# A change to a kernel

A Trainium2 kernel in raw Bass. Each change is traced through the code before it is run; then its result is given, and at the end why.

## The inputs

From the reference program:

~~~python
D_MODEL = 1024
BATCH = 1
SEQ = 512
DEPTH = 1
HEAD_DIM = 64
A_HEADS = 8
A_Q_RANK = 256
A_V_LATENT = 128
IDX_HEADS = 8
IDX_DIM = 64
B_HEADS = 8
D_FF = 2816
MAX_TOPK = 256
Q_BLOCK = 128
ROPE_THETA = 10000.0
EPS = 1e-6
A_WIDTH = A_HEADS * HEAD_DIM
B_WIDTH = B_HEADS * HEAD_DIM
IN_SPLITS = (A_Q_RANK, HEAD_DIM, A_V_LATENT, IDX_DIM, IDX_HEADS,
             B_WIDTH, B_WIDTH, B_WIDTH, D_MODEL, D_MODEL)
IN_COLS = sum(IN_SPLITS)
CHUNK = 64
D_MIX = D_MODEL
M_HEADS = 4
M_WIDTH = D_MIX // 2
M_HEAD_DIM = M_WIDTH // M_HEADS
CONV_WIDTH = 4
A_HEADS_2 = 4
A_WIDTH_2 = D_MIX - M_WIDTH
A_HEAD_DIM = A_WIDTH_2 // A_HEADS_2
A_QK_DIM = A_HEAD_DIM // 2
IN_SIZES = (2 * M_WIDTH, M_WIDTH, M_WIDTH, M_HEADS, M_HEADS, A_WIDTH_2, A_WIDTH_2, A_WIDTH_2)
IN_COLS_2 = sum(IN_SIZES)
IN_SPLITS_2 = tuple(int(s) for s in np.cumsum(IN_SIZES)[:-1])
N_GROUPS = 4
EXPERTS_PER_GROUP = 8
N_EXPERTS = N_GROUPS * EXPERTS_PER_GROUP
TOP_K = 2
D_EXPERT = D_MODEL // 2
def setup_inputs(seed=0):
    out = dict(first_inputs(seed))
    for name, value in second_inputs(seed + 1).items():
        if name != "x":
            out[name + "_2"] = value
    return out
def setup_inputs(seed=0):
    import zlib
    import numpy as np
    out = dict(_drawn_inputs(seed))
    spreads = {}
    factors = {'g_cq': 3.033,
     'g_q_a': 5.344,
     'g_k_a': 6.546,
     'g_ffn2': 3.176,
     'norm1_w_2': 2.833,
     'b_igate_2': 64.0,
     'conv_b_2': 37.592,
     'm_norm_w_2': 40.44,
     'q_norm_w_2': 5.538,
     'k_norm_w_2': 5.764,
     'lambda_k1_2': 64.0,
     'a_norm_w_2': 33.112,
     'b_group_2': 29.056,
     'b_expert_2': 39.336,
     'norm2_w_2': 8.0}
    for name, (base, spread) in spreads.items():
        noise = np.random.default_rng([zlib.crc32(name.encode()), seed]).standard_normal(out[name].shape)
        drawn = base * np.exp(spread * noise) if base else spread * noise
        out[name] = __import__('jax').numpy.asarray(drawn.astype(out[name].dtype))
    for name, factor in factors.items():
        out[name] = (out[name] * factor).astype(out[name].dtype)
    return out
~~~

## The kernel

This version passes the check below. Parts that the changes do not touch are left out, as marked.

~~~python
import collections
import contextlib
import functools
import itertools
import numpy as np
import concourse.bass as bass
from concourse import mybir
F32 = mybir.dt.float32
F32R = mybir.dt.float32r
I32 = mybir.dt.int32
ALU = mybir.AluOpType
ACT = mybir.ActivationFunctionType
AX = mybir.AxisListType
NEG = -1.0e30
REPL = -3.0e38
EPS = 1e-6
CAP = 1024
NSTAGE, NSPLIT, AHEAD = 5, 4, 2
# ... lines 19 to 26 stand in the diff
    at = 0
    for name, n in [("g_ffn1", 8), ("g_mix", 8), ("g_cq", 2), ("g_q_a", 1), ("g_k_a", 1), ("g_ffn2", 8),
                    ("norm1", 8), ("conv_w", 32), ("conv_b", 8), ("m_norm", 1), ("q_norm", 1), ("k_norm", 1),
                    ("a_norm", 1), ("bi", 1), ("bf", 1), ("lq1", 1), ("lq2", 1), ("lk1", 1), ("lk2", 1),
                    ("inv_freq", 1), ("sgn", 1), ("norm2", 8), ("b_r", 1), ("eps", 1), ("one", 1)]:
# ... lines 32 to 35 left out
MATS = ["ident", "ones", "blk64", "perm", "tru"]
RMATS = ["ntri", "nones", "mstrict", "mpos", "dmask", "tru"]
# ... lines 38 to 54 left out
NLATE = 108
# ... lines 56 to 73 left out
        self.t, self.before, self.at = t, before, at
class Ring:
    def __init__(self, tiles):
        self.slots = collections.deque([t, None, n] for n, t in enumerate(tiles))
    def take(self, until):
        t, before, at = self.slots.popleft()
# ... lines 80 to 83 left out
        self.t, self.until, self.turn = tiles, [None] * len(tiles), 0
    def take(self, until, n=None):
        if n is None:
            n = self.turn = (self.turn + 1) % len(self.t)
        before, self.until[n] = self.until[n], until
# ... lines 89 to 91 left out
class Counts:
# ... lines 93 to 95 left out
        self.sems, self.n, self.at, self.real, self.engine = {}, {}, {}, False, None
# ... lines 97 to 100 left out
    def did(self, stream, *key, by=1):
        name = stream if by == 16 else self.OWN.get(stream, self.engine)
        n = self.n[name] = self.n.get(name, 0) + by
        if not self.real:
            assert (stream,) + key not in self.at, (stream, key)
            self.at[(stream,) + key] = name, n
        assert self.at[(stream,) + key] == (name, n)
        return self.sem(name), by
    def after(self, stream, *key):
        if not self.real:
            return None, 1
        name, n = self.at[(stream,) + key]
        return self.sem(name), n
class Nothing:
    def then_inc(self, sem, by):
        return self
# ... lines 117 to 119 left out
    def wait_ge(self, sem, value):
        if self.e is not None and self.passed.get(id(sem), 0) < value:
            self.passed[id(sem)] = value
            self.e.wait_ge(sem, value)
    def matmul(self, *a, **k):
        return self.e.matmul(*a, **k) if self.e is not None else Nothing()
# ... lines 126 to 145 left out
    def max(self, *a, **k):
        return self.e.max(*a, **k) if self.e is not None else Nothing()
# ... lines 148 to 151 left out
    def dma_start(self, *a, **k):
        return self.e.dma_start(*a, **k) if self.e is not None else Nothing()
# ... lines 154 to 159 left out
def build(nc, A, out):
    with contextlib.ExitStack() as ctx:
        counts = Counts(nc, ctx)
        did, after = counts.did, counts.after
        place = [(nc.sbuf_base + 63) // 64 * 64]
        names = [0]
        def sb(shape, dt=F32, name="t"):
            names[0] += 1
            size = int(np.prod(shape[1:])) * 4
            t = nc.alloc_sbuf_tensor_at(f"{name}_{names[0]}", shape, dt, offset=place[0])
            place[0] += (size + 63) // 64 * 64
            assert place[0] <= nc.sbuf_usable_end, (name, place[0], nc.sbuf_usable_end)
            return t
        def pair(shape, name="t"):
            return sb(shape, F32R, name + "H"), sb(shape, F32R, name + "L")
        def twice(size, name):
            at = place[0]
            t = sb([128, size], F32, name)
            return t, nc.alloc_sbuf_tensor_at(name + "L", [128, size], F32R, offset=at)
        def ring(n, shape, name):
            return Ring([sb(shape, F32, name) for _ in range(n)])
        banks = Banks([ctx.enter_context(nc.psum_tensor(f"bank{i}", [128, 512], F32)) for i in range(8)])
        x_place = place[0]
        xT = sb([128, 8, 512], F32, "xT")
        h = pair([128, 8, 512], "h")
        stage = [twice(CAP, f"stage{i}") for i in range(NSTAGE)]
        wH_place = place[0]
        wH = [sb([128, CAP], F32R, f"wH{i}") for i in range(NSPLIT)]
        cols = sb([128, NCOLS], F32, "cols")
        mats = sb([128, len(MATS), 128], F32, "mats")
        rmats = sb([128, len(RMATS), 128], F32R, "rmats")
# ... lines 191 to 202 stand in the diff
        ang, nn = [nc.alloc_sbuf_tensor_at(n, [128, 512], F32, offset=top_end - 18432 + 2048 * k) for k, n in enumerate(("ang", "nn"))]
        posi = nc.alloc_sbuf_tensor_at("posi", [128, 512], I32, offset=top_end - 14336)
        h_rows = nc.dram_tensor("token_rows", (512, 1024), F32).ap()
        gate_d = nc.dram_tensor("gates", (16, 128, 512), F32).ap()
        def col(name, k=0):
            at = COLS[name][0] + k
            return cols[:, at:at + 1]
        def mat(name):
            return mats[:, MATS.index(name), :]
        def wcols(name, c0, n, k0=0, K=8):
            v = A[name].rearrange("(k p) n -> p k n", p=128)
            return v[:, k0:k0 + K, c0:c0 + n]
        stages, highs = Ring(stage), Ring(wH)
        units = []
        ahead = [AHEAD]
        def unit(parts, k, n, until, whole=False):
# ... lines 219 to 231 left out
        def dense(steps, key, parts, K, act, until, ready=None, n=None):
# ... lines 233 to 237 left out
        def rows(steps, name, part, n, act, until, kk, b4=None):
# ... lines 239 to 270 left out
        def barrier(steps, *events):
            steps.append(Step("barrier", events=events))
# ... lines 273 to 318 left out
        REG = [(0, 0, 0), (1, 0, 512), (2, 0, 1024), (1, 384, 896)]
        PARTS = ((0, 0, 512), (1, 512, 512), (2, 1024, 256))
        def mixer1():
# ... lines 322 to 332 left out
            mark2 = place[0]
# ... lines 334 to 338 left out
            mark3 = place[0]
# ... lines 340 to 440 left out
            def turn_p(p):
                i, _, hh = jobs[2 * p]
# ... lines 443 to 445 left out
            def expand(grp):
                i, g, _ = jobs[4 * grp]
# ... lines 448 to 719 left out
            for m in range(8):
# ... lines 721 to 724 left out
                if m == 1:
                    second = steps.pop()
                    add(Step("dense_pair", pair=(first, second)))
                    add(Step("add_x", key=("mix1", 0), bank=first.bank, m=0, by=None, ready=("mm", "wo", 0)))
                    operand(steps, "g_ffn2", 0, ("x", "mix1", 0))
                add(Step("add_x", key=("mix1", m), bank=b, m=m, by=None, ready=("mm", "wo", m)))
                operand(steps, "g_ffn2", m, ("x", "mix1", m))
            return steps, M
        def mixer2():
            steps = []
            add = steps.append
            M = Unit()
            place[0] = mark0
            M.hm = hm = pair([128, 4, 512], "hm")
            at = place[0]
# ... lines 740 to 752 stand in the diff
            M.raw, cv = sb([128, 515], F32, "raw"), ring(2, [128, 512], "cv")
            M.mq, M.mk = [pair([128, 512], "mq") for _ in range(2)], [pair([128, 512], "mk") for _ in range(2)]
            sos, M.em = ring(2, [128, 512], "so"), sb([128, 512], F32, "em")
            M.sel = sb([128, 4], F32R, "sel")
            assert place[0] <= top_end
# ... lines 758 to 765 left out
            def conv_split(m):
                hd, dst, scale = m % 4, (M.mq if m < 4 else M.mk)[m % 2], 1.0 if m < 4 else float(128 ** -0.5)
# ... lines 768 to 782 left out
            def chunk(hd, which):
                name, dst, scale = (("q_norm", M.aq, 0.125), ("k_norm", M.ak, 1.0))[which]
                t = dst[hd % 2]
                c = chunks[hd, which] = Chunk(("aqk", hd, which), proj[hd, which], "blk64", name, (t[0][:, :], t[1][:, :]), tiles, scale,
                                              held=[("mm", "lg", 4 * hd - 5)] if hd >= 2 else [], times="norm1")
# ... lines 788 to 1042 left out
            evict()
            fill()
            values(3)
            fill()
# ... lines 1047 to 1056 stand in the diff
                    operand(steps, "norm2", m - 1, ("x", "mix2", m - 1))
            evict()
            operand(steps, "norm2", 7, ("x", "mix2", 7))
            assert outs[0] == 8
            return steps, M
        NGR = 3
        def moe():
# ... lines 1064 to 1074 stand in the diff
            M.R["tf"], M.R["ei"] = sb([128, NB + NX], F32, "tf"), sb([128, NX + 1], F32, "eif")
# ... lines 1076 to 1082 stand in the diff
                             e8=[8], d8=[8], c8=[8], j8=[8], J=[8, 64]).items():
                M.R[k] = sb([128] + s, F32, k)
            both = sb([128, 256], F32, "em32")
            M.R["em"], M.R["a32"] = both[:, 0:128].rearrange("p (a n) -> p a n", n=32), both[:, 128:256].rearrange("p (a n) -> p a n", n=32)
            M.R["over"] = both[:, 0:224].rearrange("p (a n) -> p a n", n=7)
# ... lines 1088 to 1090 left out
            assert place[0] <= rows_at + 4096 * NGR, place[0] - rows_at
            b = dense(steps, ("router",), wcols("w_r", 0, 128), 8, h, ("lgT",), "norm")
            steps[-1].gain = "norm2"
# ... lines 1094 to 1103 left out
            place[0] = x_place
            M.sg, M.hF = [[sb([128, 4 * BLK], F32, name) for _ in range(2)] for name in ("sgT", "hF")]
            M.yo = pair([128, 1024], "yo")
            M.gu = [sb([128, 512], F32, "guS") for _ in range(2)]
            assert place[0] <= x_place + 16384
            place[0] = rows_at
            M.xg = ring(NGR, [128, 1024], "xg")
            for slot in M.xg.slots:
                slot[1] = ("ei",)
            M.xF2 = sb([128, 2, 8, BLK], F32, "xF")
# ... lines 1114 to 1129 stand in the diff
                large.slots[k][1] = [e for e in dict.fromkeys(untils) if e]
            def weights(src, k, n, until):
                u = Unit()
                u.i, u.parts, u.size, u.ahead, u.inner, u.whole = len(units), [(0, src)], k * n, ahead[0], False, True
                u.raw = large.take([until])
                u.raw.at = "B%d" % u.raw.at
                u.F = u.raw.t[:, :].rearrange("p (k n) -> p k n", k=k)
                units.append(u)
# ... lines 1138 to 1141 left out
                add(Step("fetch", n=n, xg=xg[n]))
            def turn_x(n):
                add(Step("turn_x", n=n, xg=xg[n], bank=banks.take(("xT", n), 2)))
# ... lines 1145 to 1150 stand in the diff
                    if name == "w_down_2":
                        w = A[name].rearrange("e (p k) n -> e p k n", p=128)[bass.ds(reg, 1), :, 2 * c:2 * c + 2, :]
                    else:
                        w = A[name].rearrange("e (c p k) n -> e c p k n", c=2, p=128)[bass.ds(reg, 1), c]
# ... lines 1155 to 1232 left out
        mix2, M2 = mixer2()
        experts, M3 = moe()
        R = M3.R
        xF, hF, yo, xt, ei = M3.xF, M3.hF, M3.yo, M3.xt, M3.ei
# ... lines 1237 to 1240 left out
        def pe_program(pe):
# ... lines 1242 to 1331 left out
            def mixer1_stage(steps, M):
                for s in steps:
# ... lines 1334 to 1391 left out
                    elif s.kind == "b1":
                        pe.wait_ge(*after("kb_zero", n % 2))
                        pe.wait_ge(*after("qk", n // 2, 1))
                        for j in range(4):
                            bk, off, _ = REG[j]
# ... lines 1397 to 1402 left out
                    elif s.kind == "b2":
                        pe.wait_ge(*after("sp", n))
                        for j in range(4):
                            bk, off, _ = REG[j]
# ... lines 1407 to 1436 left out
            def mixer2_stage(steps, M):
                for s in steps:
# ... lines 1439 to 1475 left out
                    elif s.kind == "head_scores":
                        k = n % 2
                        pe.wait_ge(*after("conv", 4 + n))
                        for j in range(4):
                            bk, off, _ = REG[j]
# ... lines 1481 to 1525 left out
                    elif s.kind == "dvalues":
# ... lines 1527 to 1532 left out
                        t.then_inc(*did("mm", "dval", n))
# ... lines 1534 to 1537 left out
            def expert_steps(steps):
                for s in steps:
# ... lines 1540 to 1576 left out
                    elif s.kind == "spread":
                        pe.wait_ge(*after("onehot", n))
                        K = 128 if n < NB else BLK
                        for i, use in s.places:
                            c, tt = i // 4, i % 4
# ... lines 1582 to 1592 left out
            def moe_stage(steps, M):
                for s in steps:
# ... lines 1595 to 1597 left out
                    elif s.kind == "factors":
                        pe.wait_ge(*after("acc", "norm2", 7))
# ... lines 1600 to 1602 left out
                        t.then_inc(*did("mm", "factors"))
# ... lines 1604 to 1609 left out
                    elif s.kind == "turn_xT":
# ... lines 1611 to 1613 left out
                        t.then_inc(*did("mm", "xt", n, q))
                    elif s.kind == "choose":
# ... lines 1616 to 1624 left out
                        for tt in range(4):
                            t = pe.matmul(s.bank2.t[:, 0:32], rones[:, :], M.a32r[:, tt, :], start=tt == 0, stop=tt == 3)
                        t.then_inc(*did("mm", "counts"))
                    elif s.kind == "first":
                        pe.wait_ge(*after("first",))
                        for n in range(4):
                            for i in range(2):
                                pe.wait_ge(*after("xt", n, i))
                        for c in range(2):
# ... lines 1634 to 1640 stand in the diff
                        pe.wait_ge(*after("tables_in",))
                        free(s.bank)
                        for k in range(8):
# ... lines 1644 to 1670 left out
        def act_program(act):
# ... lines 1672 to 1679 left out
            def round_weights(u):
                act.wait_ge(*after("land%d" % u.raw.at, u.i))
                free(u.high)
                act.activation(u.high.t[:, 0:u.size], u.raw.t[0][:, 0:u.size], ACT.Copy).then_inc(*did("w_hi", u.i))
# ... lines 1684 to 1694 left out
            def norm(s):
# ... lines 1696 to 1700 left out
                act.activation(rn[:, :], s.bank.t[:, :], ACT.Ln, bias=col("eps"), scale=1.0 / 1024).then_inc(*did("nln", g))
                act.wait_ge(*after("nln", g))
                act.activation(rn[:, :], rn[:, :], ACT.Exp, scale=-0.5).then_inc(*did("nr", g))
            def operand(s):
                act.wait_ge(*after(*s.ready))
                act.activation(h[0][:, s.k, :], xT[:, s.k, :], ACT.Copy, scale=col(s.gain, s.k)).then_inc(*did("hh", s.gain, s.k))
            def square(s):
                act.wait_ge(*after(*s.ready))
                if s.k == 0:
                    act.activation(acc[:, :], xT[:, 0, :], ACT.Square).then_inc(*did("acc0", s.gain))
                else:
                    if s.k > 2:
                        act.wait_ge(*after("acc", s.gain, s.k - 2))
                    act.activation(xsq[s.k % 2][:, :], xT[:, s.k, :], ACT.Square).then_inc(*did("sq", s.gain, s.k))
            def rsqrt(bank, r, D, ln, done):
                table("log_exp")
                act.activation(r, bank, ACT.Ln, bias=col("eps"), scale=1.0 / D).then_inc(*did(*ln))
                act.wait_ge(*after(*ln))
                act.activation(r, r, ACT.Exp, scale=-0.5).then_inc(*did(*done))
            def chunk_copy(s):
                y, key = s.y.t, s.key
                if not s.times:
                    act.wait_ge(*after("mm", *key))
                    free(s.y)
                    act.activation(y[:, :], s.bank.t[:, :], ACT.Copy).then_inc(*did("cy", *key))
# ... lines 1726 to 1733 left out
            def chunk_turn(s):
# ... lines 1735 to 1740 left out
                act.activation(s.out[0], s.y.t[:, :], ACT.Copy, scale=s.scale).then_inc(*did("chi", *s.key))
            def split_rows(s):
# ... lines 1743 to 1745 left out
                for tt in range(4):
                    act.activation(s.out[0][:, tt, :], s.banks[tt].t[:, :], ACT.Copy, scale=rcol[:, tt, 0:1]).then_inc(*did("hi_" + name, tt))
# ... lines 1748 to 1908 left out
            def mixer2_stage(steps, M):
                for s in steps:
# ... lines 1911 to 1975 left out
                    elif s.kind == "head_exp_g":
# ... lines 1977 to 1979 left out
                        for j in range(3):
                            o, N = REG[j][2], 512 - 128 * j
                            act.activation(M.D[:, o + 128:o + N], s.bG.t[:, 128 * j + 128:512], ACT.Exp, bias=M.gcol[:, j, n:n + 1], scale=-1.0).then_inc(*did("mdg", n, j))
                    elif s.kind == "head_split":
# ... lines 1984 to 1986 left out
                        act.activation(M.S[0][:, :], M.D[:, :], ACT.Copy).then_inc(*did("msh", n))
# ... lines 1988 to 1996 left out
                    elif s.kind == "head_inv":
# ... lines 1998 to 2000 left out
                        act.activation(a[:, :], a[:, :], ACT.Exp, scale=-1.0).then_inc(*did("minv", n))
# ... lines 2002 to 2009 left out
                    elif s.kind == "head_out":
                        act.wait_ge(*after("hg", n))
                        act.activation(M.hm[0][:, n, :], s.s.y.t[:, :], ACT.Copy).then_inc(*did("hmh", n))
# ... lines 2013 to 2023 left out
                    elif s.kind == "turn_a":
                        hd, i = n // 4, n % 4
                        act.wait_ge(*after("mm", "turn_a", n))
                        if hd:
                            act.wait_ge(*after("mm", "dval", hd - 1))
                        act.activation(M.PT[0][:, 0:i + 1, 128 * i:128 * i + 128], s.bank.t[:, 0:128 * i + 128].rearrange("p (q n) -> p q n", n=128), ACT.Copy).then_inc(*did("dpth", n))
                    elif s.kind == "dvalues":
                        act.wait_ge(*after("mm", "dval", n))
                        free(s.y)
                        act.activation(s.y.t[:, :], s.bank.t[:, :], ACT.Copy).then_inc(*did("dy", n))
# ... lines 2034 to 2036 left out
                    elif s.kind == "dfinish":
# ... lines 2038 to 2041 left out
                        act.activation(M.ha[0][:, n, :], s.y.t[:, :], ACT.Copy, scale=1.0 - (0.8 - 0.6 * 1.0)).then_inc(*did("hah", n))
            def expert_steps(steps):
                for s in steps:
                    n = s.n
                    if s.kind == "project":
                        if s.i == 1:
# ... lines 2048 to 2051 left out
                            act.activation(M3.gu[n % 2][:, :], s.bank.t[:, :], ACT.Copy, scale=M3.rs[:, n:n + 1]).then_inc(*did("gucopy", n))
# ... lines 2053 to 2059 left out
                    elif s.kind == "down":
                        if n >= 2:
                            act.wait_ge(*after("mm", "spread", spread_ahead(n), 7))
                        for c in range(2):
                            act.wait_ge(*after("mm", "dn", n, 3, c))
                            act.activation(yo[0][rows_of_block(n), 512 * c:512 * c + 512], s.bank.t[BLK * c:BLK * c + BLK, :], ACT.Copy).then_inc(*did("yoh", n, c))
# ... lines 2066 to 2068 left out
            def moe_stage(steps, M):
                for s in steps:
                    n, q = s.n, s.k
                    if s.kind == "factors":
                        act.wait_ge(*after("mm", "factors"))
                        table("log_exp")
                        act.activation(R["rc"][:, :], s.bank.t[:, 0:4], ACT.Ln, bias=col("eps"), scale=1.0 / 1024).then_inc(*did("rcln"))
                        act.wait_ge(*after("rcln",))
                        act.activation(rcol[:, :, 0], R["rc"][:, :], ACT.Exp, scale=-0.5).then_inc(*did("rcol", "norm2"))
                    elif s.kind == "router_copy":
                        act.wait_ge(*after("mm", "router"))
                        act.activation(M.lgT[:, :], s.bank.t[0:36, :], ACT.Copy).then_inc(*did("lgT"))
                    elif s.kind == "turn_xT":
                        act.wait_ge(*after("mm", "xt", n, q))
                        act.activation(xt[:, n, 512 * q:512 * q + 512], s.bank.t[:, :], ACT.Copy).then_inc(*did("xt", n, q))
                    elif s.kind == "choose":
                        act.wait_ge(*after("a4",))
                        table("log_exp")
                        act.activation(R["a4"][:, :, :], R["a4"][:, :, :], ACT.Exp).then_inc(*did("a4e"))
# ... lines 2088 to 2099 stand in the diff
                        count = act.value_load(ei[0:1, NX:NX + 1], min_val=0, max_val=NX)
                    else:
                        expert_steps([s])
                def region(x):
# ... lines 2104 to 2127 left out
        def dve_program(dve):
# ... lines 2129 to 2132 left out
            def remainder(u):
                dve.wait_ge(*after("w_hi", u.i))
                dve.tensor_tensor(u.raw.t[1][:, 0:u.size], u.raw.t[0][:, 0:u.size], u.high.t[:, 0:u.size].bitcast(F32), ALU.subtract).then_inc(*did("w_lo", u.i))
# ... lines 2136 to 2153 left out
            def operand(s):
                dve.wait_ge(*after("hh", s.gain, s.k))
                dve.scalar_tensor_tensor(h[1][:, s.k, :], xT[:, s.k, :], col(s.gain, s.k), h[0][:, s.k, :].bitcast(F32), ALU.mult, ALU.subtract).then_inc(*did("h", s.gain, s.k))
            def square(s):
                if s.k:
                    dve.wait_ge(*after("sq", s.gain, s.k))
                    dve.wait_ge(*(after("acc", s.gain, s.k - 1) if s.k > 1 else after("acc0", s.gain)))
                    dve.tensor_tensor(acc[:, :], acc[:, :], xsq[s.k % 2][:, :], ALU.add).then_inc(*did("acc", s.gain, s.k))
            def add_x(s):
                key, m = s.key, s.m
                dve.wait_ge(*after(*s.ready))
                if s.by:
                    dve.scalar_tensor_tensor(xT[:, m, :], s.bank.t[:, :], s.by, xT[:, m, :], ALU.mult, ALU.add).then_inc(*did("x", *key))
# ... lines 2167 to 2174 left out
            def chunk_norm(s):
                y = s.y.t
                dve.wait_ge(*after("cr", *s.key))
                dve.scalar_tensor_tensor(y[:, :], y[:, :], col(s.gain), s.rr.t[:, :], ALU.mult, ALU.mult).then_inc(*did("cg", *s.key))
            def chunk_turn(s):
# ... lines 2180 to 2191 left out
                low(s.out[1], y[:, :], s.out[0], s.scale).then_inc(*did("c", *key))
            def split_rows(s):
                name = s.key[0]
                for tt in range(4):
                    dve.wait_ge(*after("hi_" + name, tt))
                    dve.scalar_tensor_tensor(s.out[1][:, tt, :], s.banks[tt].t[:, :], rcol[:, tt, 0:1], s.out[0][:, tt, :].bitcast(F32),
                                             ALU.mult, ALU.subtract).then_inc(*did(name, tt))
            def rope_tables():
# ... lines 2200 to 2203 left out
                dve.tensor_scalar(ang[:, :], ang[:, :], col("inv_freq"), None, ALU.mult).then_inc(*did("ra", 1))
# ... lines 2205 to 2402 left out
            def mixer2_stage(steps, M):
                for s in steps:
# ... lines 2405 to 2466 left out
                    elif s.kind == "conv_in":
# ... lines 2468 to 2476 left out
                        dve.tensor_scalar(y[:, :], x[:, 0:512], col("conv_w", m), col("conv_b", m), ALU.mult, ALU.add).then_inc(*did("cvt", m, 0))
                        for j in range(1, 4):
                            dve.wait_ge(*after("cvt", m, j - 1))
                            dve.scalar_tensor_tensor(y[:, :], x[:, j:j + 512], col("conv_w", 8 * j + m), y[:, :], ALU.mult, ALU.add).then_inc(*did("cvt", m, j))
                    elif s.kind == "conv_split":
                        dve.wait_ge(*after("convh", m))
                        low(s.out[1][:, :], s.y.t[:, :], s.out[0][:, :], s.scale).then_inc(*did("conv", m))
# ... lines 2484 to 2511 left out
                    elif s.kind == "head_r":
                        y = s.s.y.t
                        dve.wait_ge(*after("hr", n))
                        dve.scalar_tensor_tensor(y[:, :], y[:, :], col("m_norm"), s.s.rr.t[:, :], ALU.mult, ALU.mult).then_inc(*did("hg", n))
# ... lines 2516 to 2544 left out
                    elif s.kind == "dfinish":
                        y = s.y.t
                        dve.wait_ge(*after("dr", n))
                        dve.scalar_tensor_tensor(y[:, :], y[:, :], col("a_norm"), s.rr.t[:, :], ALU.mult, ALU.mult).then_inc(*did("dg", n))
                        dve.wait_ge(*after("hah", n))
                        low(M.ha[1][:, n, :], y[:, :], M.ha[0][:, n, :], 1.0 - (0.8 - 0.6 * 1.0)).then_inc(*did("ha", n))
# ... lines 2551 to 2553 left out
                ins.then_inc(*did(*key))
                dve.wait_ge(*after(*key))
            def wide(ap, shape, axis=2):
# ... lines 2557 to 2563 stand in the diff
                dve.wait_ge(*after("rcol", "norm2"))
                then(dve.tensor_tensor(R["lg"][:, :, :], s.bank.t[:, 0:144].rearrange("p (a n) -> p a n", a=4), wide(rcol[:, :, 0], [128, 4, 36]), ALU.mult), "lg")
                dve.wait_ge(*after("br",))
                then(dve.tensor_tensor(R["lg"][:, :, :], R["lg"][:, :, :], wide(R["br"][:, :], [128, 4, 36], 1), ALU.add))
            def choose(s, M):
                iota, oo, ps = late("iota"), R["oo"], R["ps"]
# ... lines 2570 to 2602 left out
                then(dve.tensor_tensor(R["over"][:, :, :], wide(R["ct"][:, :], [128, 32, 7]), wide(iota[:, 1:8], [128, 32, 7], 1), ALU.is_gt))
# ... lines 2604 to 2651 left out
            def expert_steps(steps):
                for s in steps:
                    n = s.n
                    if s.kind == "turn_x":
                        dve.wait_ge(*after("mm", "gu", n - 2, 1, 1))
                        dve.wait_ge(*after("mm", "xT", n))
                        dve.wait_ge(*after("gain_in", 7))
                        dve.tensor_tensor(xF[n % 2], s.bank.t[:, :].rearrange("p (k n) -> p k n", k=8), wide(gain2[:, :], [128, 8, BLK]), ALU.mult).then_inc(*did("xT", n))
# ... lines 2660 to 2672 left out
                    elif s.kind == "onehot":
# ... lines 2674 to 2679 left out
                        dve.tensor_scalar(M3.ohr[0:K, :], M3.toks[0:K, :], ids, None, ALU.is_equal).then_inc(*did("onehot", n))
                    elif s.kind == "add":
                        for i, use in s.places:
                            c, tt = i // 4, i % 4
# ... lines 2684 to 2686 left out
                            else:
                                dve.wait_ge(*after("h_rows", tt))
                            dve.tensor_tensor(xt[:, tt, 512 * c:512 * c + 512], use.t[:, :], xt[:, tt, 512 * c:512 * c + 512], ALU.add).then_inc(*did("add", n, i))
                    elif s.kind == "barrier":
                        for e in s.events:
                            dve.wait_ge(*after(*e))
# ... lines 2693 to 2698 stand in the diff
                    elif s.kind == "router":
                        router(s, M)
                    elif s.kind == "choose":
# ... lines 2702 to 2733 left out
        def pool_program(pool):
            def ffn_stage(steps):
                for s in steps:
                    if s.kind == "rope_tables":
                        pool.dma_start(posi[:, :], A["positions"].partition_broadcast(128).rearrange("p a n -> p (a n)")).then_inc(*did("pos_in", by=16))
# ... lines 2739 to 2741 left out
            def mixer1_stage(steps, M):
                for s in steps:
                    n = s.n
                    if s.kind == "load_wuv":
                        pool.wait_ge(*after("mm", "down", "g_ffn1", 1, 7))
                        pool.dma_start(M.wuvF[:, :, :], A["w_uv_a"].rearrange("h c d -> c h d")).then_inc(*did("wuv_in", by=16))
                        at = COLS["norm2"][0]
                        for k in range(8):
                            pool.dma_start(gain2[32 * (k % 4):32 * (k % 4) + 32, 4 * (k // 4):4 * (k // 4) + 4],
                                           A["cols"][:, at + k:at + k + 1].rearrange("(l b) o -> l (b o)", b=4), allow_slow_non_contiguous=True).then_inc(*did("gain_in", k, by=16))
                    elif s.kind == "gate":
                        pool.wait_ge(*after("gt", n))
                        pool.dma_start(gate_d[n], s.gt.t[:, :]).then_inc(*did("gst%d" % (n % 2), n, by=16))
                    elif s.kind == "load_gate":
# ... lines 2756 to 2759 left out
                        pool.dma_start(s.sg.t[:, :], gate_d[n]).then_inc(*did("sg%d" % s.sg.at, n, by=16))
# ... lines 2761 to 2765 left out
            def expert_steps(steps):
                for s in steps:
                    n, k = s.n, s.n % 2
                    if s.kind == "fetch":
# ... lines 2770 to 2773 left out
                        pool.indirect_dma_start(out=s.xg.t[0:BLK, :], out_offset=None, in_=h_rows[:, :],
                                                in_offset=bass.IndirectOffsetOnAxis(ap=M3.tok[:, n:n + 1], axis=0),
                                                bounds_check=511, oob_is_err=False).then_inc(*did("xg%d" % s.xg.at, n, by=16))
                    elif s.kind == "barrier":
                        for e in s.events:
# ... lines 2779 to 2786 stand in the diff
                    if s.kind == "store_h":
                        for q in range(2):
                            pool.wait_ge(*after("xt", s.n, q))
                        pool.dma_start(h_rows[s.n * 128:(s.n + 1) * 128, :], xt[:, s.n, :]).then_inc(*did("h_rows", s.n, by=16))
# ... lines 2791 to 2810 left out
        def sp_program(sp):
            def load(u, reg=None):
                if u.size > CAP:
                    for e in u.raw.before:
                        sp.wait_ge(*after(*e))
                    src = u.parts[0][1]
                    sp.dma_start(u.F, src(reg) if callable(src) else src).then_inc(*did("land%s" % u.raw.at, u.i, by=16))
                    return
                if u.raw.before:
                    sp.wait_ge(*after(*u.raw.before))
                for n, (at, src) in enumerate(u.parts):
                    src = src(reg) if callable(src) else src
                    a, b = src.shape[-2], src.shape[-1]
                    last = n == len(u.parts) - 1
                    sp.dma_start(u.raw.t[0][:, at:at + a * b].rearrange("p (a b) -> p a b", a=a), src).then_inc(
                        *did("land%d" % u.raw.at, u.i, *(() if last else ("part", n)), by=16))
            sp.dma_start(cols[:, :], A["cols"]).then_inc(*did("cols_in", by=16))
            for k in range(4):
                sp.dma_start(xT[:, 2 * k:2 * k + 2, :], A["x"][:, 2 * k:2 * k + 2, :]).then_inc(*did("x_in%d" % k, by=16))
                if k == 0:
                    load(units[0])
            nm = len(MATS) * 128
            load(units[1])
            sp.dma_start(mats[:, :, :].rearrange("p a b -> p (a b)"), A["mats"][:, 0:nm]).then_inc(*did("mats_in", by=16))
# ... lines 2835 to 2841 stand in the diff
            regs = [sp.value_load(ei[0:1, x:x + 1], min_val=0, max_val=NB - 1) for x in range(NX)]
            def region(x):
                seen = dict(sp.passed)
                with sp.when(count, x):
                    for u in units[M3.main:]:
                        if u.x == x:
                            load(u, regs[x])
                    sp.wait_ge(*after("add", NB + x, 7))
# ... lines 2850 to 2852 left out
                sp.passed = seen
            region(0)
            for i in range(8):
                c, tt = i // 4, i % 4
                sp.wait_ge(*after("add", NB // 2 - 1, i))
                sp.dma_start(out[tt * 128:(tt + 1) * 128, 512 * c:512 * c + 512], xt[:, tt, 512 * c:512 * c + 512]).then_inc(*did("out", i, by=16))
            sp.wait_ge(*after("out", 7))
# ... lines 2860 to 2867 left out
        with nc.Block() as block:
            @block.sync
            def _(e):
                run(sp_program, Lane(e), "sync_done")
            @block.tensor
            def _(e):
                run(pe_program, Lane(e), "matmul_done")
            @block.scalar
            def _(e):
                run(act_program, Lane(e), "scalar_done")
            @block.vector
            def _(e):
                run(dve_program, Lane(e), "vector_done")
            @block.gpsimd
            def _(e):
# ... lines 2883 to 2930 left out
~~~

## The check

Each version is built for the chip and then run in the instruction-level simulator with its race detector on. The run must end, and the outputs must be finite and agree with the reference within bounds. A version can fail by a data race, a semaphore race, a deadlock, NaN or inf, wrong values, a read of memory that it has not written, or a refusal by the build. The simulator fills memory that was never written with NaN and refuses most reads of bytes that still belong to an earlier tile.

## Change 1, to the kernel above

~~~diff
--- before.py
+++ after.py
@@ -19,8 +19,7 @@
 NB = 32
 BLK = 64
 NX = 15
-NMOE = 11
-NLOW = 4
+NBIG = 10
 BIG = 8192
 COLS = {}
 def _cols():
@@ -191,12 +190,10 @@
         rident, rones = sb([128, 128], F32R, "rident"), sb([128, 128], F32R, "rones")
         rpos, rdm = rmats[:, 3, :], rmats[:, 4, :]
         rn, rcol = sb([128, 512], F32, "rn"), sb([128, 4, 4], F32, "rcol")
-        gain2 = sb([128, 8], F32, "gain2")
+        gain2, lates = sb([128, 8], F32, "gain2"), sb([128, NLATE], F32, "late")
         mark0 = place[0]
         top_end = nc.sbuf_usable_end // 64 * 64 - 6144
         rstage = nc.alloc_sbuf_tensor_at("rstage", [128, len(RMATS) * 128], F32, offset=nc.sbuf_usable_end // 64 * 64 - 16384)
-        moe_top = top_end - 4096 * NMOE
-        moe_low = moe_top - 4096 * NLOW
         acc = nc.alloc_sbuf_tensor_at("acc", [128, 512], F32, offset=top_end)
         xsq = [nc.alloc_sbuf_tensor_at(f"xsq{k}", [128, 512], F32, offset=top_end + 2048 + 2048 * k) for k in range(2)]
         cs, sn = [nc.alloc_sbuf_tensor_at(n, [128, 512], F32, offset=top_end - 4096 + 2048 * k) for k, n in enumerate(("cs", "sn"))]
@@ -740,13 +737,13 @@
             M.D = sb([128, 1280], F32, "D")
             M.S = pair([128, 1280], "S")
             place[0] = at
-            M.ha = ha = pair([128, 4, 512], "ha")
+            M.ha_place, M.ha = place[0], pair([128, 4, 512], "ha")
+            ha, M.ha_end = M.ha, place[0]
             tiles = rings(3, 3)
             M.mv = mv = pair([128, 4, 512], "mv")
             M.gcol, M.lam = sb([128, 4, 4], F32, "gcol"), sb([128, 4], F32, "lam")
             M.aq, M.ak = [pair([128, 512], "aq")], [pair([128, 512], "ak")]
             mark2 = place[0]
-            assert moe_top >= mark2 - 8192
             rows_place = place[0]
             M.ir, M.fr, M.br, M.mr = [sb([4, 512], F32, "row") for _ in range(4)]
             M.gmr = [nc.alloc_sbuf_tensor_at(f"gate_rows{k}", [128, 512], F32R, offset=rows_place + 2048 * k)[64:100, :] for k in (1, 3)]
@@ -1047,10 +1044,6 @@
             finish(3)
             fill()
             for m in range(8):
-                if m == 2:
-                    for n in reversed(range(NMOE + NLOW)):
-                        t = [nc.alloc_sbuf_tensor_at(f"stage_moe{n}{part}", [128, 1024], dt, offset=moe_low + 4096 * n) for part, dt in (("", F32), ("L", F32R))]
-                        stages.slots.appendleft([t, ("mm", "dval", 3), NSTAGE + n])
                 add_out(m, 1, ha, "ha" if m == 0 else None)
                 if m:
                     evict()
@@ -1064,11 +1057,11 @@
             steps = []
             add = steps.append
             M = Unit()
-            place[0] = mark0
-            M.xt = sb([128, 4, 1024], F32, "xt")
+            M.xt = nc.alloc_sbuf_tensor_at("xt", [128, 4, 1024], F32, offset=M2.ha_place)
+            assert M2.ha_end - M2.ha_place == 16384 and M2.ha_place - mark0 == 2 * BIG
+            place[0] = M2.ha_end + NBIG * BIG
             M.tok = sb([BLK, NB + NX], I32, "tok")
             M.ei = sb([128, NX + 1], I32, "ei")
-            M.late = sb([128, NLATE], F32, "late")
             M.tp = sb([128, NB // 2], F32, "tp")
             w12 = sb([128, 8], F32, "w12")
             M.R = {"w1": w12[:, 0:4], "w2": w12[:, 4:8], "w12": w12, "bd": sb([128, 36], F32, "bd"), "br": sb([128, 36], F32, "br")}
@@ -1076,7 +1069,6 @@
             M.R["rc"], M.R["p1"] = sb([128, 4], F32, "rc"), sb([128, 4, 2], F32, "p1")
             M.rs = sb([128, NB + NX], F32, "rs")
             M.a32r = sb([128, 4, 32], F32R, "a32r")
-            mark3 = place[0]
             rows_at = place[0] = x_place + 16384
             for k, s in dict(lg=[4, 36], gm=[4], a4=[4, 4], oh=[4, 4], oo=[2, 4, 32], m8=[8, 32],
                              v1=[4], v2=[4], gw=[4], vm=[4], ct=[32], nx=[32], cx=[32], on=[32], dx=[32], ps=[4, 32],
@@ -1114,16 +1106,17 @@
             M.xF = [M.xF2[:, k, :, :] for k in range(2)]
             M.ohr = nc.alloc_sbuf_tensor_at("onehot", [128, 512], F32R, offset=place[0])
             M.oh, M.toks = [sb([128, 512], F32, name) for name in ("oh", "toks")]
-            held = [(wH_place - 4096 * (NSTAGE - at) if at < NSTAGE else moe_low + 4096 * (at - NSTAGE), until) for _, until, at in stages.slots]
-            held += [(wH_place + 4096 * at, until) for _, until, at in highs.slots]
-            areas = [(at, at + 4096, until) for at, until in held]
-            areas += [(mark3, moe_low, ("x", "mix2", 7)), (place[0], x_place + 49152, ("mm", "router")), (top_end, top_end + 6144, ("mm", "factors"))]
-            low_end, bigs = wH_place + 4096 * NSPLIT, []
-            spots = [low_end - BIG * (k + 1) for k in range((low_end - place[0]) // BIG)]
-            spots += [top_end + 6144 - BIG * (k + 1) for k in range((top_end + 6144 - mark3) // BIG)]
+            low_end = wH_place + 4096 * NSPLIT
+            areas = [(wH_place - 4096 * (NSTAGE - at), until) for _, until, at in stages.slots] + [(wH_place + 4096 * at, until) for _, until, at in highs.slots]
+            areas = sorted((at, at + 4096, until) for at, until in areas) + [(place[0], x_place + 49152, ("mm", "router"))]
+            areas += [(mark0, M2.ha_place, ("mm", "w2o", 0, 7)), (M2.ha_end, M2.ha_end + 16384, ("ha", 3)), (M2.ha_end + 16384, M2.ha_end + NBIG * BIG, ("mm", "dval", 3)),
+                      (top_end, top_end + 6144, ("mm", "factors"))]
+            freed = [("mm", "dval", 3), ("mm", "w2o", 0, 7), ("ha", 3)] + [("mm", "w2o", 1, m) for m in range(8)] + [("mm", "router"), ("mm", "factors")]
+            spots = [low_end - BIG * (k + 1) for k in range((low_end - place[0]) // BIG)] + [mark0, mark0 + BIG] + [M2.ha_end + BIG * k for k in range(NBIG)]
+            bigs = []
             for spot in spots:
-                over = [k for k, (a, b, _) in enumerate(areas) if a < spot + BIG and spot < b]
-                bigs.append((max(over), spot, [areas[k][2] for k in over]))
+                over = [until for a, b, until in areas if a < spot + BIG and spot < b]
+                bigs.append((max(freed.index(e) for e in over), spot, over))
             bigs.sort()
             large = Ring([nc.alloc_sbuf_tensor_at(f"large{k}", [128, BIG // 4], F32, offset=spot) for k, (_, spot, _) in enumerate(bigs)])
             for k, (_, _, untils) in enumerate(bigs):
@@ -1145,6 +1138,8 @@
             def of(n, name, c):
                 if name == "w_down_2":
                     return A[name][n].rearrange("(p k) n -> p k n", p=128)[:, 2 * c:2 * c + 2, :]
+                if n < 2:
+                    return A[name][n].rearrange("(k p) n -> p k n", p=128)[:, 4 * c:4 * c + 4, :]
                 return A[name][n].rearrange("(c p k) n -> c p k n", c=2, p=128)[c]
             def picked(x, name, c):
                 def src(reg):
@@ -1634,7 +1629,7 @@
                             free(s.banks[c])
                             for k in range(4):
                                 for tt in range(4):
-                                    t = pe.matmul(s.banks[c].t[:, 128 * k:128 * k + 128], xt[:, tt, 512 * c:512 * c + 512].rearrange("p (m k) -> p m k", k=4)[:, :, k],
+                                    t = pe.matmul(s.banks[c].t[:, 128 * k:128 * k + 128], xt[:, tt, 512 * c + 128 * k:512 * c + 128 * k + 128],
                                                   M.oh[:, 128 * tt:128 * tt + 128], start=tt == 0, stop=tt == 3, skip_group_check=True)
                             t.then_inc(*did("mm", "first", c))
                     elif s.kind == "table":
@@ -2088,12 +2083,11 @@
                         act.wait_ge(*after("v21",))
                         act.activation(R["v2"][:, :], R["v2"][:, :], ACT.Exp).then_inc(*did("v2e"))
                     elif s.kind == "first":
-                        act.wait_ge(*after("gain_in", 7))
                         for c in range(2):
                             act.wait_ge(*after("mm", "first", c))
                             for k in range(4):
                                 t = act.activation(M.xF2[:, :, 4 * c + k, :], s.banks[c].t[:, 128 * k:128 * k + 128].rearrange("p (e n) -> p e n", e=2),
-                                                   ACT.Copy, scale=gain2[:, 4 * c + k:4 * c + k + 1])
+                                                   ACT.Copy, scale=col("norm2", 4 * c + k))
                             t.then_inc(*did("xT", 0, c))
                     elif s.kind == "count":
                         act.wait_ge(*after("ei",))
@@ -2557,7 +2551,7 @@
                 return ap.unsqueeze(axis).broadcast_to(shape)
             def late(name):
                 a, b = LATE[name]
-                return M3.late[:, a:b]
+                return lates[:, a:b]
             def router(s, M):
                 dve.wait_ge(*after("late_in",))
                 dve.wait_ge(*after("mm", "lg36"))
@@ -2693,6 +2687,7 @@
             def moe_stage(steps, M):
                 for s in steps:
                     if s.kind == "fold":
+                        dve.wait_ge(*after("acc", "norm2", 7))
                         dve.tensor_scalar(R["bd"][0:36, :], mat("ident")[0:36, 0:36], col("b_r")[0:36, :], None, ALU.mult).then_inc(*did("bd"))
                         dve.wait_ge(*after("mm", "br"))
                         dve.tensor_copy(R["br"][:, :], s.bank.t[:, 0:36]).then_inc(*did("br"))
@@ -2779,8 +2774,6 @@
                             pool.wait_ge(*after(*e))
             def moe_stage(steps, M):
                 late_at = (len(MATS) + len(RMATS)) * 128
-                pool.wait_ge(*after("x", "mix2", 7))
-                pool.dma_start(M.late[:, :], A["mats"][:, late_at:late_at + NLATE]).then_inc(*did("late_in", by=16))
                 pool.wait_ge(*after("mm", "router"))
                 pool.dma_start(M.toks[:, :], A["mats"][:, late_at + NLATE:]).then_inc(*did("toks_in", by=16))
                 for s in steps:
@@ -2835,7 +2828,15 @@
             load(units[2])
             load(units[3])
             sp.dma_start(rstage[:, :], A["mats"][:, nm:nm + len(RMATS) * 128]).then_inc(*did("rstage", by=16))
-            for u in units[4:M3.main]:
+            late_at = nm + len(RMATS) * 128
+            sp.dma_start(lates[:, :], A["mats"][:, late_at:late_at + NLATE]).then_inc(*did("late_in", by=16))
+            small, big = [[u for u in units[4:M3.main] if (u.size > CAP) == k] for k in (False, True)]
+            for u in small[:-6] + big[0:2]:
+                load(u)
+            for k, u in enumerate(small[-6:]):
+                load(u)
+                load(big[2 + k])
+            for u in big[8:]:
                 load(u)
             sp.wait_ge(*after("ei",))
             count = sp.value_load(ei[0:1, NX:NX + 1], min_val=0, max_val=NX)
~~~

### Trace

1. Inventory.
   - Constants: `NMOE`, `NLOW` go, `NBIG = 10` comes.
   - `lates` (108 floats) is allocated before `mark0`. `moe_top` and `moe_low` go.
   - Mixer2 records `ha_place` and `ha_end`, loses one assert, and loses the 15 `stage_moe` slots.
   - Moe: `xt` moves onto `ha`; small tiles move to `ha_end + 81920`; `late` and `mark3` go.
   - The `large` areas, spots and sort key are rewritten.
   - `of` has a new layout for `n < 2`; the PE `first` slice and the ACT `first` scale change.
   - `late()` reads `lates`; DVE `fold` gains a wait; Pool loses a wait and the late DMA; SP gets the late DMA and a new load order.

2. Addresses, relative to `x_place`. xT 16384, h 32768, stages 20480, wH 16384 make 86016. cols has 99 columns by the printed list, padded to 448. Adding mats 2560, rmats 3072, rident and rones 1024, rn 2048, rcol 64, gain2 64 and lates 448 gives `mark0` = 95744. hm is a pair of 8192, so `ha_place` = mark0+16384 and `ha_end` = mark0+32768 = 128512. Both halves of the new assert hold, because `place[0] = at` returns to the end of hm.

3. Does the small-tile block fit? It starts at 128512+81920 = 210432. Sizes: tok 192, ei 64, tp 64, w12 64, bd 192, br 192, tf 192, eif 64, rc 64, p1 64, rs 192, a32r 512, sum 1856, end 212288. With about 208 KiB usable and a base at 0, some 500 bytes remain. The exact base and end are not printed, so this is tight but adds up.

4. top_end = about 212,800−6144, about 206,650: acc to about 208,700, xsq[0] to about 210,750, xsq[1] to about 212,800. The small tiles therefore lie over xsq, and the last `ha_end` spot lies over acc and xsq. Is `bd`, the earliest write, safe? `fold` now begins `dve.wait_ge(*after("acc", "norm2", 7))`, the instruction that reads xsq[1] last; the ACT writes of xsq precede it through `sq`. `br` follows `bd`. `rc` follows `("mm", "factors")`, behind the same event. The choose tiles follow `rcol`. Closed by the added wait.

5. Can that wait deadlock? `operand(steps, "norm2", 7, ...)` is the last mixer2 step and fold is a moe step. The step that calls DVE `square` is not printed, but PE `factors` already needs the same event. ACT needs nothing from fold to produce `sq` 7. No cycle appears.

6. xt on ha. ACT writes xt after `("mm", "xt", n, q)`. TensorE matmuls complete in program order, as the Trainium skill's tensor-engine page says, so the earlier w2o part 1 reads of ha are finished. DVE writes of ha came before those reads. No `large` tile is placed there: the spots from mark0 up are mark0, mark0+8192, then from `ha_end`.

7. Spots above. k=0,1 cover 128512–144896 with until ("ha",3): this must contain `rings(3, 3)`, whose body is not shown. The old assert bounded `mark2` by top_end−45056+8192 = about 169,800 with old mark0 95296. After ha (128064) come R, mv 16384, gcol and lam 128, aq and ak 8192, so R ≤ about 17,000; eight 2048-byte tiles give exactly 16384. If so mv starts at 144896, where the ("mm","dval",3) area starts. The last use of tiles is the DVE `low` of dfinish 3, which signals `ha` 3; ACT's `hah` and the PE's reads come before it.
   k=2..8 end at 202240, below top_end: dval 3 only. The same event guarded nearly the same bytes (from 145408) before. k=9 is 202240–210432 and overlaps both dval 3 and factors; `over` carries both and SP waits for both.
   The mark0 pair holds hm, last read by ("mm","w2o",0,7).

8. Low spots. `place[0]` is x+16384+12288+4096+4096 = x+36864, so (86016−36864)/8192 = 6 spots exactly. Bytes below 49152 carry router; stages and wH carry their own untils. Does `freed.index` find each? The last five stage takers are w2o 1 m=4..7 and router, the last four highs m=5..7 and router, assuming one 512-element unit per m. `freed` lists all w2o 1 m and router. An unlisted event would raise ValueError at build; the body of `add_out` is not shown. Every spot meets some area, so `max` is never empty.

9. SP order. Sorted ring: seven dval 3, two w2o 0 7, two ha 3, six low, factors last: 18. `small[-6:]` is w2o 1 m=3..7 and router. SP loads all other small ones, then big[0], big[1] behind dval 3. Could ACT block on an unloaded unit before dval 3 happens? With AHEAD 2, rounding during w2o 0 7 reaches w2o 1 m=1, already in `small[:-6]`. The stage slot of w2o 1 m=2 was last held by w2o 0 m=5, which precedes. big[2..6] need dval 3; big[7] needs w2o 0 7 and comes after the router load. The later ones wait on events whose small weights are already issued. factors needs x and acc, no big load. No cycle. `small` and `big` partition the units and keep relative order, so each land count matches program order.

10. Layout. For blocks 0 and 1, output partition p of slot k now is feature 512c+128k+p. `"(k p) n -> p k n"` sliced 4c..4c+4 gives weight row (4c+k)·128+p, the same. Scale `col("norm2", 4 * c + k)` is norm2 at that feature. Shape stays [128,4,512]. `xF2[:, :, 4c+k, :]` with e=2 is exactly blocks 0 and 1; blocks from 2 and the picked ones still use turn_x with gain2 and the old layout. Down is untouched: its contraction is over expert columns. Dropping `gain_in` on ACT is right, since ACT no longer reads gain2; cols was used long before.

11. lates: a fresh region before mark0, written once by SP; the DVE router waits `late_in` first, full 16. Its offset nm+6·128 equals the old `late_at`. Pool's dropped x wait leaves `("mm", "router")`, which guards toks. Other readers of the old `M.late` in unprinted lines would stay in error; none is printed.

12. Weighing. Nothing printed fails. The riskiest access is `bd` over xsq, closed by the fold wait. Residual risks are the margin of some 500 bytes, the size of `rings`, and `freed.index`. A pass is the likelier forecast.

Verdict before the run: it passes the check (chance of passing: 77 in 100).

### Result

The version passed the check. It also gave the right result on a Trainium2 chip.

## Why change 1 passed

A near version failed with a data race:

~~~text
RaceCondition: Single-core race (core 0)
WRITE(bd_158_227) without proper synchronization with prior op READ(xsq1_78) which is DVE instruction #1298, but this WRITE is only synchronized with DVE instructions through #1296.
Prior Instruction I-17089 : DVE TensorTensor wait:S[vector_done]>=1047 out=[dt.float32@acc_76_set:[[512, 128], [1, 512]]] in=[dt.float32@acc_76_set:[[512, 128], [1, 512]], dt.float32@xsq1_78_set:[[512, 128], [1, 512]]] op=AluOpType.add  update:S[vector_done]++1
[cut]
~~~

From that version to this one:

~~~diff
--- before.py
+++ after.py
@@ -2688,4 +2688,5 @@
                 for s in steps:
                     if s.kind == "fold":
+                        dve.wait_ge(*after("acc", "norm2", 7))
                         dve.tensor_scalar(R["bd"][0:36, :], mat("ident")[0:36, 0:36], col("b_r")[0:36, :], None, ALU.mult).then_inc(*did("bd"))
                         dve.wait_ge(*after("mm", "br"))
~~~

The risky spot is the new home of the small MoE tiles. `place[0] = M2.ha_end + NBIG * BIG` puts them, with the base taken as 0, at 210432. After `tok`, `ei`, `tp` and `w12` (384 bytes), the 144 bytes of `bd` cover 210816 to 210960 (its padded slot ends at 211008). `bd` overlies `xsq[1]`, the buffer that the message names.

The line that keeps this right is `dve.wait_ge(*after("acc", "norm2", 7))`, the first statement of `fold`. Event 7 is signalled by the add that reads `xsq[7 % 2]`, that is `xsq[1]`. Each add waits for the one before it, so the last reads of `xsq[0]` are covered too.

The near version differs only by lacking this line. Its message names the pair: the write of `bd_158_227` against the read of `xsq1_78` by DVE instruction #1298, an add into `acc_76`, while the write is synchronized only through #1296. Both instructions sit on the Vector engine, so the rule comes from the message: queue order alone does not order a write after an earlier read. The Trainium skill's Vector engine page measures only a same-engine read after a write as unsafe. It does not settle this write after a read, and the near version on a chip is not run.

The trace in hindsight. The forecast was right. Step 4 decided it: it found the small tiles over `xsq` and closed the overlap with the wait in `fold`, the very line that the near version lacks. The recounts hold: block start 210432, sum 1856, end 212288, 18 large spots.



Step 3 took the base as 0. Step 7 guessed the body of `rings`. Step 8 assumed the units of `add_out`. Step 9 assumed the order of units around `dval` 3. Step 4 called `bd` the earliest write, though some writers of the small tiles are in lines left out. The pass settles the fit, the lookups in `freed` and the load order for this build and check.

To carry over. When tiles are moved onto scratch of an earlier stage, compute the byte overlap and find a completion wait from the scratch's last reader to the first new write, even if both run on the Vector engine.
